# A change to a kernel

A Trainium2 kernel in Tile. Each change is traced through the code before it is run; then its result is given, and at the end why.

## The inputs

From the reference program:

~~~python
D_MODEL = 1024
BATCH = 1
SEQ = 512
DEPTH = 2
POOL_WINDOWS = (2, 4, 8, 16)
N_POOL_GROUPS = len(POOL_WINDOWS)
POOL_WIDTH = D_MODEL
POOL_GROUP = POOL_WIDTH // N_POOL_GROUPS
SSD_EXPAND = 2
SSD_INNER = SSD_EXPAND * D_MODEL
SSD_HEAD_DIM = 64
SSD_HEADS = SSD_INNER // SSD_HEAD_DIM
SSD_GROUPS = 4
SSD_HEADS_PER_GROUP = SSD_HEADS // SSD_GROUPS
SSD_STATE = 128
SSD_CONV = 5
SSD_CHUNK = 128
SSD_CONV_CH = SSD_INNER + 2 * SSD_GROUPS * SSD_STATE
N_BRANCHES = 2
D_FF = 2816
FFN_CONV = 3
ALPHA = (2 * DEPTH) ** 0.25
BETA = (8 * DEPTH) ** -0.25
LN_EPS = 1e-5
RMS_EPS = 1e-5
IN_SPLITS = (POOL_WIDTH, POOL_WIDTH + SSD_INNER, POOL_WIDTH + SSD_INNER + SSD_CONV_CH,
             POOL_WIDTH + SSD_INNER + SSD_CONV_CH + 2 * SSD_HEADS)
IN_COLS = IN_SPLITS[-1] + N_BRANCHES * D_MODEL
kernel_name = 'hybrid_pool_ssd_convffn_encoder'
_drawn_inputs = setup_inputs
def setup_inputs(seed: int = 0) -> dict:
    key = jax.random.key(seed)
    ks = jax.random.split(key, 21)
    nrm = lambda k, shp, sc: jax.random.normal(k, shp, jnp.float32) * sc
    L = DEPTH
    dt0 = jnp.exp(jax.random.uniform(ks[8], (L, 2, SSD_HEADS), jnp.float32,
                                     np.log(1e-3), np.log(1e-1)))
    return {
        'x': nrm(ks[0], (BATCH, SEQ, D_MODEL), 1.0),
        'w_in': nrm(ks[1], (L, D_MODEL, IN_COLS), D_MODEL ** -0.5),
        'pool_w': nrm(ks[2], (L, N_POOL_GROUPS, POOL_GROUP, POOL_GROUP), POOL_GROUP ** -0.5),
        'pool_scale': 1.0 + nrm(ks[3], (L, POOL_WIDTH), 0.02),
        'ssd_conv_w': nrm(ks[4], (L, SSD_CONV, SSD_CONV_CH), SSD_CONV ** -0.5),
        'ssd_conv_b': nrm(ks[5], (L, SSD_CONV_CH), 0.02),
        'a_log': jnp.log(jax.random.uniform(ks[6], (L, 2, SSD_HEADS), jnp.float32, 1.0, 16.0)),
        'dt_bias': dt0 + jnp.log(-jnp.expm1(-dt0)),
        'd_skip': 1.0 + nrm(ks[7], (L, SSD_HEADS), 0.02),
        'ssd_norm_g': 1.0 + nrm(ks[9], (L, SSD_INNER), 0.02),
        'w_ssd_proj': nrm(ks[10], (L, SSD_INNER, D_MODEL), SSD_INNER ** -0.5),
        'w_out': nrm(ks[11], (L, D_MODEL, D_MODEL), BETA * D_MODEL ** -0.5),
        'ln1_g': 1.0 + nrm(ks[12], (L, D_MODEL), 0.02),
        'ln1_b': nrm(ks[13], (L, D_MODEL), 0.02),
        'w_up': nrm(ks[14], (L, D_MODEL, 2 * D_FF), D_MODEL ** -0.5),
        'ffn_conv_w': nrm(ks[15], (L, FFN_CONV, 2 * D_FF), FFN_CONV ** -0.5),
        'ffn_conv_b': nrm(ks[16], (L, 2 * D_FF), 0.02),
        'w_down': nrm(ks[17], (L, D_FF, D_MODEL), BETA * D_FF ** -0.5),
        'ln2_g': 1.0 + nrm(ks[18], (L, D_MODEL), 0.02),
        'ln2_b': nrm(ks[19], (L, D_MODEL), 0.02),
    }
def setup_inputs(seed=0):
    import zlib
    import numpy as np
    out = dict(_drawn_inputs(seed))
    spreads = {}
    factors = {'pool_scale': 8.0,
     'ssd_conv_b': 6.519,
     'd_skip': 8.0,
     'ssd_norm_g': 8.0,
     'ffn_conv_b': 6.077}
    for name, (base, spread) in spreads.items():
        noise = np.random.default_rng([zlib.crc32(name.encode()), seed]).standard_normal(out[name].shape)
        drawn = base * np.exp(spread * noise) if base else spread * noise
        out[name] = __import__('jax').numpy.asarray(drawn.astype(out[name].dtype))
    for name, factor in factors.items():
        out[name] = (out[name] * factor).astype(out[name].dtype)
    return out
~~~

## The kernel

This version passes the check below. Parts that the changes do not touch are left out, as marked.

~~~python
from contextlib import ExitStack, nullcontext
from functools import partial
import concourse.bass as bass
import concourse.tile as tile
from concourse import mybir
from concourse.masks import make_identity
from concourse._compat import with_exitstack
F32 = mybir.dt.float32
F32R = mybir.dt.float32r
I32 = mybir.dt.int32
AF = mybir.ActivationFunctionType
ALU = mybir.AluOpType
PSUM = bass.MemoryType.PSUM
DRAM = bass.MemoryType.DRAM
P = 128
T = 512
D = 1024
KD = D // P
NCH = T // P
NL = 2
DFF = 2816
KF = DFF // P
ALPHA = (2 * NL) ** 0.25
EPS = 1e-5
WINDOWS = (2, 4, 8, 16)
OFF_Z = 1024
OFF_X = 3072
OFF_B = 5120
OFF_C = 5632
OFF_DT = 6144
OFF_G0 = 6208
OFF_G1 = 7232
NEG = -1.0e30
class WeightStream:
    def __init__(self, nc, tc, pool, plan, ahead, raw_bufs, bufs):
        self.nc, self.tc, self.pool = nc, tc, pool
        self.plan = plan
        self.subs = [(i, j) for i, r in enumerate(plan) for j in r["order"]]
        self.ahead = ahead
        self.raw_bufs, self.bufs = raw_bufs, bufs
        self.raw = {}
        self.raw_at = {}
        self.done = {}
        self.next_raw = 0
        self.next_sub = 0
        self.pos = 0
        self.seq = []
        self.extra = {}
    def set_order(self, seq):
        self.seq = seq
    def _load(self, i):
        r = self.plan[i]
        if i in self.raw_at:
            raw = self.raw_at[i]
        else:
            raw = self.pool.tile([P, 2048], F32, tag="wraw", name=f"wraw{i}",
                                 bufs=self.raw_bufs)
        off = 0
        for src in r["srcs"]:
            _, a, b = src.shape
            self.nc.sync.dma_start(
                raw[:, off : off + a * b].rearrange("p (a b) -> p a b", a=a), src
            )
            off += a * b
        self.raw[i] = raw
    def load(self, n):
        while self.next_raw < n:
            self._load(self.next_raw)
            self.next_raw += 1
    def _split(self, s):
        i, view = self.seq[s]
        self.load(i + 1)
        src = view(self.raw[i])
        _, a, b = src.shape
        if s in self.extra:
            pool, bufs = self.extra[s]
        else:
            pool, bufs = self.pool, self.bufs
        h = pool.tile([P, 1024], F32R, tag="wh", name=f"wh{s}", bufs=bufs)
        l = pool.tile([P, 1024], F32R, tag="wl", name=f"wl{s}", bufs=bufs)
        hv = h[:, : a * b].rearrange("p (a b) -> p a b", a=a)
        lv = l[:, : a * b].rearrange("p (a b) -> p a b", a=a)
        self.nc.scalar.copy(hv, src)
        self.nc.vector.tensor_tensor(lv, src, hv, op=ALU.subtract)
        self.done[s] = (hv, lv)
    def fill(self, n):
        with self.tc.high_priority():
            while self.next_sub < min(n, len(self.seq)):
                self._split(self.next_sub)
                self.next_sub += 1
    def get(self, ahead=None):
        self.fill(self.pos + 1 + (self.ahead if ahead is None else ahead))
        r = self.done.pop(self.pos)
        self.pos += 1
        return r
class StrassenWeights:
    def __init__(self, nc, w, pairs, sums):
        self.nc, self.pairs, self.sums = nc, pairs, sums
        self.blocks = w.rearrange("(k two p) (h c) -> two h p k c", two=2, h=2, p=P)
    def _put(self, t, src, op=None):
        dst = self.sums[:, :, t, :]
        if op is None:
            self.nc.gpsimd.dma_start(dst, src)
        else:
            self.nc.gpsimd.dma_start(dst, src, accum_op=op)
    def prepare(self, step):
        b, t = self.blocks, self.sums
        if step == 0:
            for n, (i, j) in enumerate(((0, 1), (0, 1), (1, 1), (1, 0))):
                self._put(n, b[i, j])
        elif step == 1:
            self._put(0, b[0, 0], ALU.add)
            self._put(1, b[1, 1], ALU.add)
        else:
            self._put(step, t[:, :, 0 if step == 2 else 2, :], ALU.add)
    def plan(self, first):
        n, b, t = self.pairs, self.blocks, self.sums
        raws, direct, sums = [], [], []
        def view(o, n=2):
            return lambda raw: raw[:, o : o + n * 512].rearrange("p (a b) -> p a b", a=n)
        for i in range(n):
            raws.append({"srcs": [b[0, 0, :, i : i + 1, :], b[1, 1, :, i : i + 1, :],
                                  t[:, i, 0:2, :]], "order": range(2)})
            direct.append((first + i, view(0)))
            sums.append((first + i, view(1024)))
        seq = []
        for i in range(n - 2):
            seq += [direct[i], sums[i]]
        seq += direct[-2:] + sums[-2:]
        lower, t2, t4 = [], [], []
        for i in range(0, n, 2):
            m = min(2, n - i)
            t2.append((first + len(raws), view(0, m)))
            lower.append((first + len(raws), view(m * 512, m)))
            raws.append({"srcs": [t[:, i : i + m, 2, :], b[1, 0, :, i : i + m, :]],
                         "order": range(2)})
        for i in range(0, n, 4):
            m = min(4, n - i)
            for k in range(0, m, 2):
                t4.append((first + len(raws), view(k * 512, min(2, m - k))))
            raws.append({"srcs": [t[:, i : i + m, 3, :]], "order": range(2)})
        for q in range(len(t2) - 2):
            seq += [t2[q], lower[q]]
        return raws, seq + t2[-2:] + lower[-2:] + t4
class Job:
    def __init__(self, gen, ready):
        self.gen, self.ready, self.done = gen, ready, False
class Background:
    def __init__(self):
        self.jobs = []
        self.now = 0
    def spawn(self, gen, delay=0):
        job = Job(gen, self.now + delay)
        self.jobs.append(job)
        return job
    def tick(self):
# ... lines 157 to 169 left out
    def finish(self, job):
        while not job.done:
            self.tick()
def weight_plan(l, w_in, pool_w, w_ssd_proj, w_out, w_up, w_down, down):
    raws, seq = [], []
    def rows(w, k0, k1, c0, c1):
        return w[l, k0 * P : k1 * P, c0:c1].rearrange("(k p) c -> p k c", p=P)
    def add(srcs, views):
        i = len(raws)
        raws.append({"srcs": srcs, "order": range(len(views))})
        return [(i, v) for v in views]
    def shaped(off, a, b):
        return lambda r: r[:, off : off + a * b].rearrange("p (a b) -> p a b", a=a)
    def cols(off, a, b, b0, b1):
        return lambda r: r[:, off : off + a * b].rearrange("p (a b) -> p a b", a=a)[:, :, b0:b1]
    def pair(w, c0):
        return add([rows(w, 0, KD, c0, c0 + 256)],
                   [cols(0, KD, 256, 0, 128), cols(0, KD, 256, 128, 256)])
    def ktiles(w, k0, k1, c0, n):
        return add([rows(w, k0, k1, c0, c0 + n)],
                   [shaped((k - k0) * n, 1024 // n, n) for k in range(k0, k1, 1024 // n)])
    def ssdp(g):
        r = []
        for half in range(2):
            c0 = half * 512
            r += add([rows(w_ssd_proj, 4 * g, 4 * g + 4, c0, c0 + 512)],
                     [cols(0, 4, 512, 0, 256), cols(0, 4, 512, 256, 512)])
        return r
    def bc(g):
        return add([rows(w_in, 0, KD, OFF_B + g * P, OFF_B + (g + 1) * P),
                    rows(w_in, 0, KD, OFF_C + g * P, OFF_C + (g + 1) * P)],
                   [shaped(0, KD, P), shaped(KD * P, KD, P)])
    def unit(u):
        return pair(w_in, OFF_X + 256 * u) + ktiles(w_in, 0, KD, OFF_Z + 256 * u, 256)
    def pooled(g):
        r = pair(w_in, 256 * g)
        r += pair(w_in, OFF_G0 + 256 * g)
        r += add([pool_w[l, g].rearrange("(k p) c -> p k c", p=P)], [shaped(0, 2, 256)])
        return r
    def gated(g):
        return pair(w_in, OFF_G1 + 256 * g)
    def tokens(w, kn):
        r = []
        for half in range(2):
            for k in range(0, kn, 4):
                r += ktiles(w, k, min(k + 4, kn), half * 512, 512)
        return r
    seq += add([rows(w_in, 0, KD, OFF_DT, OFF_DT + 64)], [shaped(0, KD, 64)])
    for g in range(4):
        seq += bc(g) + unit(2 * g) + unit(2 * g + 1)
        if g == 1:
            seq += pooled(0)
# ... lines 222 to 224 left out
    for g in (2, 3):
        seq += pooled(g) + gated(g)
    seq += tokens(w_out, KD)
    for j in range(0, KF, 2):
        a = pair(w_up, j * P)
        b = pair(w_up, DFF + j * P)
        seq += [a[0], b[0], a[1], b[1]]
    r, s = down.plan(len(raws))
    return raws + r, seq + s
@with_exitstack
def tile_hybrid_pool_ssd_convffn_encoder(
# ... lines 236 to 253 left out
    ffn_conv_b: bass.AP,
    w_down: bass.AP,
    ln2_g: bass.AP,
    ln2_b: bass.AP,
    out: bass.AP,
):
# ... lines 260 to 262 left out
    base = ctx.enter_context(tc.tile_pool(name="base", bufs=1))
    psa = ctx.enter_context(tc.tile_pool(name="psa", bufs=4, space=PSUM))
    psb = ctx.enter_context(tc.tile_pool(name="psb", bufs=4, space=PSUM))
    dram = ctx.enter_context(tc.tile_pool(name="dram", bufs=1, space=DRAM))
    def bank_a(name):
        return psa.tile([P, 512], F32, tag="a", name=name)
    def bank_b(name):
        return psb.tile([P, 512], F32, tag="b", name=name)
    ident = base.tile([P, P], F32, name="ident")
    make_identity(nc, ident)
    ones = base.tile([P, P], F32, name="ones")
    nc.gpsimd.memset(ones, 1.0)
    def triangle(name, pattern_step, channel, base_value):
        t = base.tile([P, P], F32, name=name)
        nc.gpsimd.affine_select(
            out=t, in_=ones, pattern=[[pattern_step, P]], compare_op=ALU.is_ge, fill=0.0,
            base=base_value, channel_multiplier=channel,
        )
        return t
    tri_f = triangle("tri_f", 1, -1, 0)
    tri_b = triangle("tri_b", -1, 1, 0)
    after = triangle("after", -1, 1, -1)
    before = triangle("before", 1, -1, -1)
    ctx.enter_context(tc.manual_schedule(engines={mybir.EngineType.PE}))
    raws, seq = [], []
    downs = [
        StrassenWeights(nc, w_down[l], KF // 2,
                        dram.tile([P, KF // 2, 4, 512], F32, name=f"wsum{l}"))
        for l in range(NL)
    ]
    for l in range(NL):
        r, s = weight_plan(l, w_in, pool_w, w_ssd_proj, w_out, w_up, w_down, downs[l])
        seq += [(i + len(raws), v) for i, v in s]
        raws += r
    wpool = ctx.enter_context(tc.tile_pool(name="wpool", bufs=1))
    ws = WeightStream(nc, tc, wpool, raws, 2, 2, 3)
    ws.set_order(seq)
    xts = {}
    def new_xt(tag):
        xts["h"] = base.tile([P, KD, T], F32R, tag="xth", name=f"xth{tag}")
        xts["l"] = base.tile([P, KD, T], F32R, tag="xtl", name=f"xtl{tag}")
    def mm3(ps, ah, al, bh, bl, first, last, resumed=False):
        mm = partial(nc.tensor.matmul, ps, skip_group_check=resumed)
        mm(lhsT=ah, rhs=bh, start=first, stop=False)
        mm(lhsT=ah, rhs=bl, start=False, stop=False)
        mm(lhsT=al, rhs=bh, start=False, stop=last)
# ... lines 309 to 322 left out
    def queue_transposes(c, xc, tag):
        for k0 in (0, 4):
            xq.append(partial(transpose_x, c, k0, xc, tag))
    def param_rows(name, srcs):
        t = small.tile([P, P], F32, tag=name, name=f"{name}c")
        o = 0
        for s in srcs:
            nc.gpsimd.dma_start(t[o : o + s.shape[0], :], s)
            o += s.shape[0]
        return t, o
    def columns(tn):
        t, n = tn
        ps = bank_b("colp")
        nc.tensor.transpose(ps[:, :n], t[:n, :], ident[:n, :n])
        nc.vector.tensor_copy(t[:, :n], ps[:, :n])
    small = ctx.enter_context(tc.tile_pool(name="small", bufs=1))
    acd = [dram.tile([64, T], F32, name=f"acd{l}") for l in range(NL)]
    asp = [dram.tile([KF // 2, P, 3, 256], F32, name=f"asp{l}") for l in range(NL)]
    xsp = dram.tile([T, D], F32, name="xsp")
    bg = Background()
    xq = []
    def feature_tiles(name, n):
        tiles = []
        for i in range(n):
            wh, wl = ws.get()
            ps = bank_a(f"{name}{i}")
            for k in range(KD):
                mm3(ps[: wh.shape[2], :], wh[:, k, :], wl[:, k, :], xts["h"][:, k, :],
                    xts["l"][:, k, :], k == 0, k == KD - 1)
                if k % 2:
                    bg.tick()
            tiles.append(ps)
        return tiles
    def first_tiles(name, n, fresh=False):
        tiles = [bank_a(f"{name}{i}") for i in range(n)]
        def transpose_to(left):
            while len(xq) > left:
                done = xq.pop(0)()
            return done
        got = [ws.get(0)] if fresh else []
        with ExitStack() as order:
            for ins in (last_load, *transpose_to(5)) if fresh else transpose_to(5):
                order.enter_context(tc.issue_after(ins.ins))
            got += [ws.get() for _ in range(n - len(got))]
        for t0, before in (
            (0, {(0, n - 1): 4, (1, n - 2): 2, (1, n - 1): 1}), (256, {(0, n - 1): 0})
        ):
            for k0 in (0, 4):
                for i in range(n):
                    if (k0 // 4, i) in before:
                        transpose_to(before[k0 // 4, i])
                    wh, wl = got[i]
                    t = slice(t0, t0 + 256)
                    for k in range(k0, k0 + 4):
                        mm3(tiles[i][: wh.shape[2], t], wh[:, k, :], wl[:, k, :],
                            xts["h"][:, k, t], xts["l"][:, k, t], k == 0, k == KD - 1)
                    bg.tick()
        return tiles
    def conv(dst, ps, taps, bias):
        mid = len(taps) // 2
        nc.scalar.activation(dst, ps, AF.Identity, bias=bias, scale=taps[mid])
        for j, tap in enumerate(taps):
            s = j - mid
            if s == 0:
                continue
            o0, o1 = max(0, -s), T - max(0, s)
            nc.vector.scalar_tensor_tensor(
                dst[:, o0:o1], ps[:, o0 + s : o1 + s], tap, dst[:, o0:o1],
                op0=ALU.mult, op1=ALU.add,
            )
    def rsqrt(pool, v, name):
        n = v.shape[1]
        i = pool.tile([P, n], I32, tag="rsi", name=f"rsi{name}", bufs=2)
        t = pool.tile([P, n], F32, tag="rst", name=f"rst{name}", bufs=2)
        nc.vector.tensor_scalar(i, v.bitcast(I32), 1, None, op0=ALU.arith_shift_right)
        nc.vector.tensor_scalar(i, i, -1.0, float(0x5F3759DF), op0=ALU.mult, op1=ALU.add)
        y = i.bitcast(F32)
        for _ in range(3):
            nc.vector.tensor_tensor(t, y, y, op=ALU.mult)
            nc.vector.scalar_tensor_tensor(t, t, -0.5, v, op0=ALU.mult, op1=ALU.mult)
            nc.vector.scalar_tensor_tensor(y, t, 1.5, y, op0=ALU.add, op1=ALU.mult)
        return y
    class Norm:
        def __init__(self, name, xcs, lnp, gt, bt, finish, final):
            self.name, self.xcs, self.lnp, self.gt, self.bt = name, xcs, lnp, gt, bt
            self.finish, self.final = finish, final
            self.sts = []
            for c in range(NCH):
                n = 4 if final and c == NCH - 1 else 2
                self.sts.append(lnp.tile([P, n, 6], F32, tag=f"st{c}", name=f"st{name}{c}"))
            self.eps = lnp.tile([P, 1], F32, tag="eps", name=f"eps{name}")
            nc.vector.memset(self.eps, EPS)
            self.warm = lnp.tile([P, 1], F32, tag="warm", name=f"warm{name}")
        def load_table(self):
            nc.scalar.activation(self.warm, self.eps, AF.Sqrt)
        def root(self, c, mv):
            v = mv[:, 1:2]
            r = self.lnp.tile([P, 3], F32, tag="root", name=f"root{self.name}{c}", bufs=2)
            y, t = r[:, 0:1], r[:, 1:2]
            nc.scalar.activation(t, v, AF.Sqrt, bias=self.eps)
            nc.vector.reciprocal(y, t)
            nc.vector.tensor_scalar(v, v, EPS, y, op0=ALU.add, op1=ALU.mult)
            nc.vector.tensor_scalar(t, v, y, -0.5, op0=ALU.mult, op1=ALU.mult)
            nc.vector.scalar_tensor_tensor(y, t, 1.5, y, op0=ALU.add, op1=ALU.mult)
            return y
        def add(self, c, c0, ps, first=False, last=False, op=ALU.add):
            c1 = c0 + ps.shape[1]
            xs = self.xcs[c][:, c0:c1]
            if first:
                nc.vector.scalar_tensor_tensor(xs, xs, ALPHA, ps, op0=ALU.mult, op1=op)
            else:
                nc.vector.tensor_tensor(xs, xs, ps, op=op)
            if last:
                self.stats(c, c0, c1)
        def stats(self, c, c0, c1):
            n = D // self.sts[c].shape[1]
            for o in range(c0, c1, n):
                nc.vector.bn_stats(self.sts[c][:, o // n, :], self.xcs[c][:, o : o + n])
        def norm(self, c, last):
            lnp, gt, bt, name = self.lnp, self.gt, self.bt, self.name
            with tc.high_priority():
                xc = self.xcs[c]
                mv = lnp.tile([P, 2], F32, tag="mv", name=f"mv{name}{c}", bufs=2)
# ... lines 446 to 459 left out
                )
                (nc.vector if last else nc.gpsimd).tensor_tensor(
                    x1, x1, bt[:, 512:], op=ALU.add
                )
                self.finish(c, xc)
    def token_projection(name, src_h, src_l, kn, norm):
        def project(ps, c, k, wh, wl):
            s = slice(c * P, (c + 1) * P)
            mm3(ps, src_h[k][:, s], src_l[k][:, s], wh, wl, k == 0, k == kn - 1)
        nblk, last_blocks, spare = kn // 2, 3, 3
        for i in range(spare):
            ws.extra[ws.pos + 2 * nblk - last_blocks + i] = (norm.lnp, spare)
        for half in range(2):
            banks = [
# ... lines 474 to 477 left out
            for b in range(nblk - tail):
                wh, wl = ws.get()
                for kk in range(2):
                    for c in range(NCH):
                        project(banks[c], c, 2 * b + kk, wh[:, kk, :], wl[:, kk, :])
            got = [ws.get(1 if half else None) for _ in range(tail)]
            for c in range(NCH):
                for b in range(tail):
                    wh, wl = got[b]
                    for kk in range(2):
                        project(banks[c], c, 2 * (nblk - tail + b) + kk,
                                wh[:, kk, :], wl[:, kk, :])
                    if half and c == NCH - 1 and xq and b < tail - 1:
                        xq.pop(0)()
                norm.add(c, half * 512, banks[c], True, True)
                if half:
                    norm.norm(c, False)
                elif c == 0:
                    norm.load_table()
    def strassen_projection(l, name, sw, tags, pool, spill, norm):
        n, final, lnp = sw.pairs, norm.final, norm.lnp
        scratch = [base.tile([P, KD, T], F32R, tag=t, name=f"{t}s{l}").bitcast(F32)
                   for t in ("xth", "xtl")]
        more = scratch[0].rearrange("p a b -> p (a b)").rearrange("p (s b) -> p s b", s=2)
        for i in range(ws.next_raw, ws.next_raw + n - 2):
            if (i - ws.next_raw) % 4 < 2:
                ws.raw_at[i] = more[:, i % 2]
        again = scratch[1].rearrange("p a b -> p (a b)")[:, : 5 * 768].rearrange(
            "p (s a b) -> p s a b", s=5, a=3)
        second = {}
        def fetch(i):
            nc.sync.dma_start(again[:, i % 5], spill[i])
        def cut(i):
            h = pool.tile([P, 4, 256], F32R, tag=f"ah{i}", name=f"{name}h{i}")
            lo = pool.tile([P, 4, 256], F32R, tag=f"al{i}", name=f"{name}l{i}")
            nc.scalar.copy(h[:, :3], again[:, i % 5])
            nc.vector.tensor_tensor(lo[:, :3], again[:, i % 5], h[:, :3], op=ALU.subtract)
            second[i] = (h, lo)
        def project(banks, cc, a, bn, bi, first, last, cols=slice(0, 512)):
            (h, lo), ai = a
            s = slice(cc * P, (cc + 1) * P)
            wh, wl = bn
            mm3(banks[cc][:, cols], h[:, ai, s], lo[:, ai, s], wh[:, bi, cols], wl[:, bi, cols],
                first, last, banks is xb)
        vb = [bank_b(f"{name}v{c}") for c in range(2)]
        yb = [bank_b(f"{name}y{c}") for c in range(2)]
        zb = [bank_a(f"{name}z{c}") for c in range(2)]
        xb = [bank_a(f"{name}x{c}") for c in range(2)]
        def both(banks, a, bn, bi, first, last):
            for cc in range(2):
                project(banks, cc, a, bn, bi, first, last)
        norm.load_table()
        for i in range(n - 2):
            d, s = ws.get(), ws.get()
            f = i == 0
            both(vb, (tags[i], 3), d, 1, f, False)
# ... lines 534 to 543 left out
            if i:
                cut(i - 1)
        d = [ws.get(), ws.get()]
        for i in (n - 2, n - 1):
            both(vb, (tags[i], 3), d[i - n + 2], 1, False, i == n - 1)
# ... lines 549 to 553 left out
        with tc.high_priority():
            for cc in range(2):
                norm.add(cc, 0, xb[cc], True)
        s = [ws.get(), ws.get()]
        for i in (n - 2, n - 1):
            both(yb, (tags[i], 1), s[i - n + 2], 0, False, i == n - 1)
# ... lines 560 to 566 left out
            norm.add(2 + cc, 0, zb[cc], True)
        nq = (n + 1) // 2
        def ks(q):
            return range(2 * q, min(2 * q + 2, n))
        for q in range(nq - 2):
            t2, b21 = ws.get(), ws.get()
            for k in ks(q):
                both(xb, (second[k], 2), t2, k - 2 * q, False, False)
            for k in ks(q):
                both(vb, (second[k], 0), b21, k - 2 * q, k == 0, False)
            if q == 0:
                cut(n - 1)
        t2 = [ws.get(), ws.get()]
        for q in (nq - 2, nq - 1):
            for k in ks(q):
                both(xb, (second[k], 2), t2[q - nq + 2], k - 2 * q, False, k == n - 1)
        with tc.high_priority():
            for cc in range(2):
                norm.add(cc, 512, xb[cc], op=ALU.subtract)
                norm.add(2 + cc, 512, xb[cc], op=ALU.subtract)
            if final:
                norm.add(3, 256, xb[1][:, 256:512])
        for cc in range(2):
            norm.stats(cc, 512, 1024)
        b21 = [ws.get(), ws.get()]
        for cc in range(2):
            for q in (nq - 2, nq - 1):
# ... lines 594 to 599 left out
        tail = 3
        ws.extra[ws.pos + nq - tail] = (lnp, 1)
        wb = [None, bank_a(f"{name}w")] if final else None
        left, right = slice(0, 256), slice(256, 512)
        for q in range(nq - tail):
            t4 = ws.get()
            for k in ks(q):
                for cc in range(2):
                    if final and cc:
                        project(xb, cc, (second[k], 1), t4, k - 2 * q, False, False, left)
                        project(wb, cc, (second[k], 1), t4, k - 2 * q, k == 0, False, right)
                    else:
                        project(xb, cc, (second[k], 1), t4, k - 2 * q, False, False)
        got = [ws.get(1) for _ in range(tail)]
        if not final:
            new_xt(f"f{l}")
        for cc in range(2):
            last = final and cc
            for cols in (left, right) if last else (slice(0, 512),):
                banks = wb if last and cols is right else xb
                for b in range(tail):
                    q = nq - tail + b
# ... lines 622 to 631 left out
    xip = xin_ctx.enter_context(tc.tile_pool(name="xip", bufs=1, side="right"))
    with tc.high_priority():
        for c in range(NCH):
            xc = xip.tile([P, D], F32, tag=f"x{c}", name=f"xi{c}")
            if c in (1, 2):
                ws.load(c)
            last_load = nc.sync.dma_start(xc, x_in[c * P : (c + 1) * P, :])
            queue_transposes(c, xc, "i")
    edge = base.tile([P, 4, 2, 8], F32, name="edge")
    for gi, w in enumerate(WINDOWS):
        half = w // 2
        for t in range(half):
            nc.gpsimd.memset(edge[:, gi, 0, t : t + 1], 1.0 / (t + half))
            nc.gpsimd.memset(edge[:, gi, 1, t : t + 1], 1.0 / (w - t))
    for l in range(NL):
        fw = ffn_conv_w[l].rearrange("j (t p) -> (j t) p", p=P)
# ... lines 648 to 656 left out
        dtb = small.tile([P, 64], F32, tag="dtb", name=f"dtb{l}")
        nc.gpsimd.dma_start(dtb, dt_bias[l].rearrange("d h -> (d h)").partition_broadcast(P))
        nea = small.tile([P, 64], F32, tag="nea", name=f"nea{l}")
        nc.gpsimd.dma_start(nea, a_log[l].rearrange("d h -> (d h)").partition_broadcast(P))
        dsk = small.tile([P, 32], F32, tag="dsk", name=f"dsk{l}")
        nc.gpsimd.dma_start(dsk, d_skip[l].partition_broadcast(P))
        def xbc_taps(ft):
            return [pcw[:, j * 24 + ft : j * 24 + ft + 1] for j in range(5)]
        def xbc_bias(ft):
            return pcb[:, ft : ft + 1]
        mix = ExitStack()
        accp = mix.enter_context(tc.tile_pool(name=f"accp{l}", bufs=1))
        acc = accp.tile([P, KD, T], F32, name=f"acc{l}")
        dt_ctx = ExitStack()
        ssd_ctx = ExitStack()
        sp = ssd_ctx.enter_context(tc.tile_pool(name=f"sp{l}", bufs=1))
        def conv_silu(ps, ft, name, tag="cv", bufs=2):
            cv = sp.tile([P, T], F32, tag=tag, name=name, bufs=bufs)
            conv(cv, ps, xbc_taps(ft), xbc_bias(ft))
            nc.scalar.activation(cv, cv, AF.Silu)
            return cv
        def transpose_tokens(src, name):
            ps = bank_b(name)
            for c in range(NCH):
                nc.tensor.transpose(
                    ps[:, c * P : (c + 1) * P], src[:, c * P : (c + 1) * P], ident
                )
            return ps.rearrange("p (c n) -> p c n", c=NCH)
        grp = {}
        def make_bc(g, tiles):
            bt = conv_silu(tiles[0], 16 + g, f"bt{l}_{g}")
            ct = sp.tile([P, T], F32, tag="ct", name=f"ct{l}_{g}", bufs=2)
            conv(ct, tiles[1], xbc_taps(20 + g), xbc_bias(20 + g))
            nc.scalar.activation(ct, ct, AF.Silu)
            return bg.spawn(bc_job(g, bt, ct), 10)
        def bc_job(g, bt, ct):
            btok = sp.tile([P, NCH, P], F32, tag="btok", name=f"btok{l}_{g}", bufs=2)
            nc.scalar.copy(btok, transpose_tokens(bt, f"btp{l}_{g}"))
            yield 1
            ps = bank_b(f"scp{l}_{g}")
            for c in range(NCH):
                s = slice(c * P, (c + 1) * P)
                nc.tensor.matmul(ps[:, s], lhsT=bt[:, s], rhs=ct[:, s], start=True, stop=True)
            sct = sp.tile([P, T], F32, tag="sct", name=f"sct{l}_{g}", bufs=2)
            nc.scalar.copy(sct, ps)
            yield 1
            grp[g] = (ct, btok, sct)
        dts = {}
        def dt_job(ps):
            raw = dtp.tile([64, T], F32, tag="dtraw", name=f"dtraw{l}")
# ... lines 707 to 714 left out
            def t(name, keep=False):
                if keep:
                    return small.tile(shp, F32, tag=name, name=f"{name}{l}")
                return dtp.tile(shp, F32, tag=name, name=f"{name}{l}")
# ... lines 719 to 755 left out
            rows = dtp.tile([64, T], F32, tag="acr", name=f"acr{l}")
# ... lines 757 to 792 left out
            tot = small.tile([P, 2, 2, 32], F32, tag="tot", name=f"tot{l}")
# ... lines 794 to 800 left out
        def x_job(u, i, cv, xtok):
            nc.scalar.copy(
                xtok[:, :, i * P : (i + 1) * P], transpose_tokens(cv, f"xt{l}_{u}_{i}")
            )
            yield 1
        def unit(u):
            nm = f"{l}_{u}"
            xtok = sp.tile([P, NCH, 256], F32, tag="xtok", name=f"xtok{nm}", bufs=2)
            xjobs = []
            for i in range(2):
                (xps,) = feature_tiles(f"xp{nm}_{i}_", 1)
                cv = conv_silu(xps, 2 * u + i, f"xc{nm}_{i}")
                xjobs.append(bg.spawn(x_job(u, i, cv, xtok), 11))
            zs = sp.tile([P, NCH, 256], F32, tag="zs", name=f"zs{nm}", bufs=3)
            wz = [ws.get() for _ in range(2)]
            for cc in range(2):
                ps = bank_a(f"zp{nm}_{cc}")
                for ci in range(2):
                    c = 2 * cc + ci
                    s = slice(c * P, (c + 1) * P)
                    for k in range(KD):
                        wh, wl = wz[k // 4]
                        mm3(ps[:, ci * 256 : (ci + 1) * 256], xts["h"][:, k, s], xts["l"][:, k, s],
                            wh[:, k % 4, :], wl[:, k % 4, :], k == 0, k == KD - 1)
                        if k % 4 == 3:
                            bg.tick()
                nc.scalar.activation(
                    zs[:, 2 * cc : 2 * cc + 2, :],
                    ps.rearrange("p (c n) -> p c n", c=2), AF.Silu,
                )
            return bg.spawn(unit_job(u, xtok, zs, xjobs), 1)
        ytiles = {}
        heads_done = [0]
        def heads_job():
# ... lines 835 to 838 left out
            def decay(h):
                m = sp.tile([P, 2, T], F32, tag="m", name=f"m{l}_{h}", bufs=3)
# ... lines 841 to 882 left out
        def unit_job(u, xtok, zs, xjobs):
# ... lines 884 to 889 left out
            def hb(tile_, c0, c1, d, h0=4 * u, nh=4):
                return tile_[:, c0:c1, d * 32 + h0 : d * 32 + h0 + nh][:, :, :, None].broadcast_to(
                    [P, c1 - c0, nh, 64]
                )
            def h4(ap):
                return ap.rearrange("p c (h q) -> p c h q", q=64)
            xw = sp.tile([P, 2, 3, 256], F32, tag="xw", name=f"xw{nm}")
# ... lines 897 to 902 left out
            y = sp.tile([P, NCH, 256], F32, tag="y", name=f"y{nm}")
# ... lines 904 to 911 left out
            for i in range(1, 4):
# ... lines 913 to 918 left out
                s_new = sp.tile([P, 512], F32, tag="st", name=f"s{nm}_{i}", bufs=3)
# ... lines 920 to 933 left out
            for c in (1, 2, 0, 3):
                ps = bank_b(f"yop{nm}_{c}")
                yo = sp.tile([P, 2, 256], F32, tag="yo", name=f"yo{nm}_{c}", bufs=2)
# ... lines 937 to 962 left out
        def norm(g, yth, ytl):
            ss = sp.tile([P, NCH, 2], F32, tag="ss", name=f"ss{l}_{g}", bufs=2)
            for i in range(2):
                for c in range(NCH):
                    sq = sp.tile([P, 256], F32, tag="yo", name=f"sq{l}_{g}_{i}_{c}", bufs=2)
# ... lines 968 to 970 left out
            rs = sp.tile([P, NCH], F32, tag="rs", name=f"rs{l}_{g}", bufs=2)
# ... lines 972 to 997 left out
        def ssd_project(g, yth, ytl):
            for j2 in range(4):
                wh, wl = ws.get()
                for ji in range(2):
                    j = 2 * j2 + ji
                    ps = bank_a(f"spp{l}_{g}_{j}")
                    for k in range(4):
                        s = slice(ji * P, (ji + 1) * P)
                        mm3(ps, wh[:, k, s], wl[:, k, s], yth[:, k, :], ytl[:, k, :],
                            k == 0, k == 3)
                        if k % 2:
# ... lines 1009 to 1014 left out
        def new_yt(g):
            pool = accp
            yts[g] = (
                pool.tile([P, 4, T], F32R, tag="yth", name=f"yth{l}_{g}"),
                pool.tile([P, 4, T], F32R, tag="ytl", name=f"ytl{l}_{g}"),
            )
            return yts[g]
        def pooling(g):
# ... lines 1023 to 1026 left out
            for i in range(2):
                nm = f"{l}_{g}_{i}"
                u = pp.tile([P, T + 16], F32, tag="u", name=f"u{nm}", bufs=1)
# ... lines 1030 to 1032 left out
                s = pp.tile([P, T + 16], F32, tag="us", name=f"us{nm}", bufs=1)
                src, n, span = u, T + 16, 1
                while span < w:
                    n -= span
                    nc.vector.tensor_tensor(s[:, :n], src[:, :n], src[:, span : span + n], op=ALU.add)
                    src, span = s, span * 2
                win = s[:, 8 - half : 8 - half + T]
                pd = pp.tile([P, T], F32, tag="pd", name=f"pd{nm}", bufs=1)
# ... lines 1041 to 1053 left out
                h = pp.tile([P, T], F32R, tag="ph", name=f"ph{nm}", bufs=2)
                lo = pp.tile([P, T], F32R, tag="pl", name=f"pl{nm}", bufs=2)
                nc.scalar.copy(h, pd)
                nc.vector.tensor_tensor(lo, pd, h, op=ALU.subtract)
                ph.append(h)
                pl.append(lo)
            gp = []
            for j in range(2):
                (gps,) = feature_tiles(f"g0p{l}_{g}_{j}", 1)
                t = pp.tile([P, T], F32, tag="gp", name=f"gp{l}_{g}_{j}", bufs=4)
                nc.scalar.activation(t, gps, AF.Sigmoid)
                gp.append(t)
            wh, wl = ws.get()
            pps = []
            for j in range(2):
                ps = bank_a(f"pop{l}_{g}_{j}")
                for k in range(2):
                    s = slice(j * P, (j + 1) * P)
                    mm3(ps, wh[:, k, s], wl[:, k, s], ph[k], pl[k], k == 0, k == 1)
                bg.tick()
                pps.append(ps)
            for j in range(2):
                pc = 40 + 2 * g + j
# ... lines 1077 to 1080 left out
        def gate1(g):
            g1 = []
            for j in range(2):
                (gps,) = feature_tiles(f"g1p{l}_{g}_{j}", 1)
                t = pp.tile([P, T], F32, tag="g1", name=f"g1{l}_{g}_{j}", bufs=2)
                nc.scalar.activation(t, gps, AF.Sigmoid)
                g1.append(t)
            return g1
        ujobs = []
        for g in range(4):
            if g == 0:
                t3 = first_tiles(f"dbc{l}_", 3, l == 0)
                for tn in prows:
                    columns(tn)
                if l == 0:
                    xin_ctx.close()
                else:
                    xctx.close()
                dtp = dt_ctx.enter_context(
                    tc.tile_pool(name=f"dtp{l}", bufs=1, side="right"))
                dt_ready = bg.spawn(dt_job(t3[0]))
                bg.spawn(heads_job())
                bg.tick()
                make_bc(0, t3[1:])
            else:
                make_bc(g, feature_tiles(f"bc{l}_{g}_", 2))
            downs[l].prepare(g)
            ujobs.append(unit(2 * g))
            ujobs.append(unit(2 * g + 1))
            if g == 0:
                bg.finish(dt_ready)
                pp_ctx = ExitStack()
                pp = pp_ctx.enter_context(tc.tile_pool(name=f"pp{l}", bufs=1, side="right"))
            if g == 1:
                p0 = pooling(0)
            if g > 0:
                bg.finish(ujobs[2 * g - 1])
                ssd_project(g - 1, *yts[g - 1])
        mh, ml = [], []
        def merge(g, gp, g1):
            for i in range(2):
                j = 2 * g + i
                nc.gpsimd.tensor_tensor(g1[i], g1[i], acc[:, j, :], op=ALU.mult)
                nc.vector.tensor_tensor(g1[i], g1[i], gp[i], op=ALU.add)
                h = mp.tile([P, T], F32R, tag=f"mh{j}", name=f"mh{l}_{j}")
                lo = mp.tile([P, T], F32R, tag=f"ml{j}", name=f"ml{l}_{j}")
                nc.scalar.copy(h, g1[i])
                nc.vector.tensor_tensor(lo, g1[i], h, op=ALU.subtract)
                mh.append(h)
                ml.append(lo)
        p1 = pooling(1)
        g10 = gate1(0)
        bg.finish(ujobs[7])
        ssd_ctx.close()
        mp = mix.enter_context(tc.tile_pool(name=f"mp{l}", bufs=1))
# ... lines 1136 to 1143 left out
        xp = xctx.enter_context(tc.tile_pool(name=f"xp{l}", bufs=1, side="right"))
        xcs = []
        xsrc = x_in if l == 0 else xsp
        for c in range(NCH):
            xc = xp.tile([P, D], F32, tag=f"x{c}", name=f"x{l}_{c}")
            nc.gpsimd.dma_start(xc, xsrc[c * P : (c + 1) * P, :])
            xcs.append(xc)
        def bcast(pool, name, src):
            t = pool.tile([P, D], F32, tag=name, name=f"{name}{l}")
            nc.gpsimd.dma_start(t, src.partition_broadcast(P))
            return t
        g1t, b1t = bcast(mp, "lng", ln1_g[l]), bcast(mp, "lnb", ln1_b[l])
        new_xt(f"m{l}")
        token_projection(f"op{l}_", mh, ml, KD, Norm(
            f"op{l}_", xcs, mp, g1t, b1t,
            lambda c, xc: queue_transposes(c, xc, f"m{l}"), False,
# ... lines 1160 to 1162 left out
        fp = ffn.enter_context(tc.tile_pool(name=f"fp{l}", bufs=1))
        ft_ctx = ExitStack()
        ft = ft_ctx.enter_context(tc.tile_pool(name=f"ft{l}", bufs=2))
        sums = []
        def ffn_taps(i):
            r = [pf0[:, i : i + 1], pf0[:, 44 + i : 45 + i], pf1[:, i : i + 1]]
            return r, pf1[:, 44 + i : 45 + i]
        first = first_tiles(f"fu{l}_", 3)
        for j in range(KF):
            if len(first) >= 2:
                gps, vps = first[:2]
                first = first[2:]
            elif len(first) == 1:
                gps, vps = first[0], feature_tiles(f"fv{l}_{j}", 1)[0]
                first = []
            else:
                gps, vps = feature_tiles(f"fg{l}_{j}", 2)
            cg = ft.tile([P, T], F32, tag="cg", name=f"cg{l}_{j}")
            cv = ft.tile([P, T], F32, tag="cvv", name=f"cvv{l}_{j}")
            conv(cg, gps, *ffn_taps(j))
            conv(cv, vps, *ffn_taps(KF + j))
            nc.scalar.activation(cg, cg, AF.Gelu)
            i = j // 2
            if j % 2 == 0:
                q = ft.tile([P, 4, 256], F32, tag="q", name=f"q{l}_{i}", bufs=1)
                a21 = ft.tile([P, 256], F32, tag="a21", name=f"a21{l}_{i}", bufs=1)
                nc.gpsimd.tensor_tensor(q[:, 0], cv[:, :256], cg[:, :256], op=ALU.mult)
                nc.gpsimd.tensor_tensor(a21, cv[:, 256:], cg[:, 256:], op=ALU.mult)
                continue
            r = ft.tile([P, 3, 256], F32, tag="r", name=f"r{l}_{i}")
            nc.gpsimd.tensor_tensor(r[:, :2].rearrange("p a t -> p (a t)"), cv, cg, op=ALU.mult)
            nc.vector.tensor_tensor(q[:, 1], a21, r[:, 1], op=ALU.subtract)
            nc.vector.tensor_tensor(q[:, 2], q[:, 0], a21, op=ALU.subtract)
            nc.vector.tensor_tensor(r[:, 2], q[:, 1], q[:, 0], op=ALU.subtract)
            nc.vector.tensor_tensor(q[:, 3], r[:, 0], r[:, 2], op=ALU.add)
            nc.gpsimd.dma_start(asp[l][i], r)
            h = fp.tile([P, 4, 256], F32R, tag=f"ah{i}", name=f"ah{l}_{i}")
            lo = fp.tile([P, 4, 256], F32R, tag=f"al{i}", name=f"al{l}_{i}")
            nc.scalar.copy(h, q)
            nc.vector.tensor_tensor(lo, q, h, op=ALU.subtract)
            sums.append((h, lo))
        ft_ctx.close()
        lnp = ffn.enter_context(tc.tile_pool(name=f"lnp{l}", bufs=1))
        g2t, b2t = bcast(lnp, "lng2", ln2_g[l]), bcast(lnp, "lnb2", ln2_b[l])
        def finish(c, xc):
            rows = slice(c * P, (c + 1) * P)
            if l == NL - 1:
                nc.sync.dma_start(y_out[rows, :512], xc[:, :512])
                q = nc.scalar if c == NCH - 1 else nc.sync
                q.dma_start(y_out[rows, 512:], xc[:, 512:])
            else:
                nc.sync.dma_start(xsp[rows, :], xc)
                queue_transposes(c, xc, f"f{l}")
# ... lines 1216 to 1221 left out
_INS = ['x', 'w_in', 'pool_w', 'pool_scale', 'ssd_conv_w', 'ssd_conv_b', 'a_log', 'dt_bias',
        'd_skip', 'ssd_norm_g', 'w_ssd_proj', 'w_out', 'ln1_g', 'ln1_b', 'w_up', 'ffn_conv_w',
        'ffn_conv_b', 'w_down', 'ln2_g', 'ln2_b']
_OUTS = [((1, 512, 1024), 'float32')]
def kernel(**inputs):
# ... lines 1227 to 1233 left out
    for name in _INS:
        a = _np.ascontiguousarray(inputs[name])
        arrays[f"in_{name}_dram"] = a
        args.append(nc.dram_tensor(f"in_{name}_dram", a.shape, _mybir.dt.from_np(a.dtype), kind="ExternalInput").ap())
    for i, (shape, dtype) in enumerate(_OUTS):
        dt = _mybir.dt.from_np(_np.dtype(dtype))
        args.append(nc.dram_tensor(f"out_{i}_dram", shape, dt, kind="ExternalOutput").ap())
# ... lines 1241 to 1246 left out
~~~

## The check

Each version is built for the chip and then run in the instruction-level simulator with its race detector on. The run must end, and the outputs must be finite and agree with the reference within bounds. A version can fail by a data race, a semaphore race, a deadlock, NaN or inf, wrong values, a read of memory that it has not written, or a refusal by the build. The simulator fills memory that was never written with NaN and refuses most reads of bytes that still belong to an earlier tile. Tile gives a tile its slot at its first write; tiles of one tag take their slots in the order in which the code first writes them, while other ready work may be reordered; a deadlock over slots is found when the kernel is built.

## Change 1, to the kernel above

~~~diff
--- before.py
+++ after.py
@@ -40,6 +40,7 @@
         self.raw_bufs, self.bufs = raw_bufs, bufs
         self.raw = {}
         self.raw_at = {}
+        self.cut_at = {}
         self.done = {}
         self.next_raw = 0
         self.next_sub = 0
@@ -72,12 +73,12 @@
         self.load(i + 1)
         src = view(self.raw[i])
         _, a, b = src.shape
-        if s in self.extra:
-            pool, bufs = self.extra[s]
+        if s in self.cut_at:
+            h, l = self.cut_at[s]
         else:
-            pool, bufs = self.pool, self.bufs
-        h = pool.tile([P, 1024], F32R, tag="wh", name=f"wh{s}", bufs=bufs)
-        l = pool.tile([P, 1024], F32R, tag="wl", name=f"wl{s}", bufs=bufs)
+            pool, bufs = self.extra.get(s, (self.pool, self.bufs))
+            h = pool.tile([P, 1024], F32R, tag="wh", name=f"wh{s}", bufs=bufs)
+            l = pool.tile([P, 1024], F32R, tag="wl", name=f"wl{s}", bufs=bufs)
         hv = h[:, : a * b].rearrange("p (a b) -> p a b", a=a)
         lv = l[:, : a * b].rearrange("p (a b) -> p a b", a=a)
         self.nc.scalar.copy(hv, src)
@@ -94,33 +95,33 @@
         self.pos += 1
         return r
 class StrassenWeights:
-    def __init__(self, nc, w, pairs, sums):
-        self.nc, self.pairs, self.sums = nc, pairs, sums
+    def __init__(self, nc, dram, l, w, pairs):
+        self.nc, self.pairs = nc, pairs
+        self.t13 = dram.tile([P, pairs, 2, 512], F32, name=f"t13_{l}")
+        self.t2 = dram.tile([P, pairs, 512], F32, name=f"t2_{l}")
+        self.t4 = dram.tile([P, pairs, 512], F32, name=f"t4_{l}")
         self.blocks = w.rearrange("(k two p) (h c) -> two h p k c", two=2, h=2, p=P)
-    def _put(self, t, src, op=None):
-        dst = self.sums[:, :, t, :]
-        if op is None:
+        b, t1, t3 = self.blocks, self.t13[:, :, 0, :], self.t13[:, :, 1, :]
+        self.steps = [
+            (t1, b[0, 1]), (t3, b[0, 1]), (self.t2, b[1, 1]), (self.t4, b[1, 0]),
+            (t1, b[0, 0], ALU.add), (t3, b[1, 1], ALU.add),
+            (self.t2, t1, ALU.add), (self.t4, self.t2, ALU.add),
+        ]
+    def prepare(self, step):
+        dst, src, *op = self.steps[step]
+        if op:
+            self.nc.gpsimd.dma_start(dst, src, accum_op=op[0], max_dma_last_dim=2048)
+        else:
             self.nc.gpsimd.dma_start(dst, src)
-        else:
-            self.nc.gpsimd.dma_start(dst, src, accum_op=op)
-    def prepare(self, step):
-        b, t = self.blocks, self.sums
-        if step == 0:
-            for n, (i, j) in enumerate(((0, 1), (0, 1), (1, 1), (1, 0))):
-                self._put(n, b[i, j])
-        elif step == 1:
-            self._put(0, b[0, 0], ALU.add)
-            self._put(1, b[1, 1], ALU.add)
-        else:
-            self._put(step, t[:, :, 0 if step == 2 else 2, :], ALU.add)
     def plan(self, first):
-        n, b, t = self.pairs, self.blocks, self.sums
+        n, b = self.pairs, self.blocks
+        self.first = first
         raws, direct, sums = [], [], []
         def view(o, n=2):
             return lambda raw: raw[:, o : o + n * 512].rearrange("p (a b) -> p a b", a=n)
         for i in range(n):
             raws.append({"srcs": [b[0, 0, :, i : i + 1, :], b[1, 1, :, i : i + 1, :],
-                                  t[:, i, 0:2, :]], "order": range(2)})
+                                  self.t13[:, i, :, :]], "order": range(2)})
             direct.append((first + i, view(0)))
             sums.append((first + i, view(1024)))
         seq = []
@@ -132,13 +133,13 @@
             m = min(2, n - i)
             t2.append((first + len(raws), view(0, m)))
             lower.append((first + len(raws), view(m * 512, m)))
-            raws.append({"srcs": [t[:, i : i + m, 2, :], b[1, 0, :, i : i + m, :]],
+            raws.append({"srcs": [self.t2[:, i : i + m, :], b[1, 0, :, i : i + m, :]],
                          "order": range(2)})
         for i in range(0, n, 4):
             m = min(4, n - i)
             for k in range(0, m, 2):
                 t4.append((first + len(raws), view(k * 512, min(2, m - k))))
-            raws.append({"srcs": [t[:, i : i + m, 3, :]], "order": range(2)})
+            raws.append({"srcs": [self.t4[:, i : i + m, :]], "order": range(2)})
         for q in range(len(t2) - 2):
             seq += [t2[q], lower[q]]
         return raws, seq + t2[-2:] + lower[-2:] + t4
@@ -286,9 +287,7 @@
     ctx.enter_context(tc.manual_schedule(engines={mybir.EngineType.PE}))
     raws, seq = [], []
     downs = [
-        StrassenWeights(nc, w_down[l], KF // 2,
-                        dram.tile([P, KF // 2, 4, 512], F32, name=f"wsum{l}"))
-        for l in range(NL)
+        StrassenWeights(nc, dram, l, w_down[l], KF // 2) for l in range(NL)
     ]
     for l in range(NL):
         r, s = weight_plan(l, w_in, pool_w, w_ssd_proj, w_out, w_up, w_down, downs[l])
@@ -499,9 +498,9 @@
         scratch = [base.tile([P, KD, T], F32R, tag=t, name=f"{t}s{l}").bitcast(F32)
                    for t in ("xth", "xtl")]
         more = scratch[0].rearrange("p a b -> p (a b)").rearrange("p (s b) -> p s b", s=2)
-        for i in range(ws.next_raw, ws.next_raw + n - 2):
-            if (i - ws.next_raw) % 4 < 2:
-                ws.raw_at[i] = more[:, i % 2]
+        for i in range(n):
+            if i % 4 > 1:
+                ws.raw_at[sw.first + i] = more[:, i % 2]
         again = scratch[1].rearrange("p a b -> p (a b)")[:, : 5 * 768].rearrange(
             "p (s a b) -> p s a b", s=5, a=3)
         second = {}
@@ -576,6 +575,9 @@
                 both(vb, (second[k], 0), b21, k - 2 * q, k == 0, False)
             if q == 0:
                 cut(n - 1)
+        parts = base.tile([P, 4, 1024], F32R, tag="xth", name=f"xthp{l}")
+        for i in range(2):
+            ws.cut_at[ws.pos + 4 + i] = (parts[:, 2 * i], parts[:, 2 * i + 1])
         t2 = [ws.get(), ws.get()]
         for q in (nq - 2, nq - 1):
             for k in ks(q):
@@ -1104,9 +1106,9 @@
                 make_bc(0, t3[1:])
             else:
                 make_bc(g, feature_tiles(f"bc{l}_{g}_", 2))
-            downs[l].prepare(g)
-            ujobs.append(unit(2 * g))
-            ujobs.append(unit(2 * g + 1))
+            for u in (2 * g, 2 * g + 1):
+                ujobs.append(unit(u))
+                downs[l].prepare(u)
             if g == 0:
                 bg.finish(dt_ready)
                 pp_ctx = ExitStack()
~~~

### Trace

1. The diff, hunk by hunk.
 - `WeightStream.__init__` gains the dict `cut_at`.
 - `_split` takes `h, l` from `cut_at[s]` if present, else from a pool as before through `extra.get`.
 - `StrassenWeights` owns three DRAM tiles, `t13` [128,11,2,512], `t2` and `t4` [128,11,512], in place of one [128,11,4,512]. Its eight `steps` replace the four-way `prepare`, and accumulating DMAs gain `max_dma_last_dim=2048`.
 - `plan` stores `self.first` and reads the new tiles.
 - `downs` is built with the new signature.
 - `raw_at` is keyed by `sw.first + i` for `i % 4 > 1` instead of by `ws.next_raw`.
 - A new tile `parts`, tag `xth`, serves as cut buffers for two subs.
 - `prepare(u)` runs after each `unit(u)`, eight times a layer.

2. `cut_at` is an empty dict until `strassen_projection` fills it, so every other sub goes to `self.extra.get(s, (self.pool, self.bufs))`, the same pair as the removed if/else. With `cut_at` hit, `pool` is not needed later in `_split`. Closed.

3. Are the four sums the same?
 - Step 0 writes t1 = b01, step 1 t3 = b01, step 2 t2 = b11, step 3 t4 = b10.
 - Step 4 gives t1 = b01 + b00, step 5 t3 = b01 + b11, step 6 t2 = b11 + t1, step 7 t4 = b10 + t2.
 - The old code put index 0 and 1 from b01 with b00 and b11 added, index 2 = b11 + index 0, index 3 = b10 + index 2.
 - The sums match, and step 6 comes after step 4, step 7 after step 6.
 The loop `for u in (2 * g, 2 * g + 1)` over g = 0..3 gives 0..7, each step once. Closed.

4. Shapes. `t13[:, :, 0, :]` is [128,11,512]; `b[0, 1]` is "p k c" = [128,11,512] from 2816 = 11·2·128 rows and 2·512 columns. `t2` and `t4` are the same shape. `dst, src, *op` unpacks both two- and three-tuples. All are fp32, and the accumulate is issued from gpsimd, as the Trainium skill's DMA page requires of per-element accumulation.

5. Does the new contiguous layout break the accumulate? In step 7 both sides are contiguous, 5632 elements a row, where the old tensor had runs of 512. The DMA page gives the accumulate unit 2048 elements at most. `max_dma_last_dim=2048` is set on exactly the accumulating DMAs; 5632 = 4·1408, so a cut within that bound exists. Whether the builder takes that argument cannot be seen in printed lines; its unit, elements or bytes (512 fp32), allows an even cut either way. No fault shown.

6. Order of the accumulates. The DMA page warns that an accumulate beside another access of the same bytes loses writes and that a shared queue does not order them. Step 4 on t1 follows step 0 on t1; step 6 reads t1 and rewrites t2; step 7 reads t2. These are tiles of the `dram` pool, so Tile records RAW, WAR and WAW and places a completion wait for each. Splitting into three tiles removes no true dependence. Closed by the tiles being tracked.

7. DRAM names: `t13_0`, `t2_0`, `t4_0`, then `_1`. Could both layers share a one-buffer tag? `triangle` assigns four simultaneously live tiles to one variable `t` in a `bufs=1` pool with differing `name`, so the name separates them. Distinct names, distinct tags.

8. `plan` sources. Raw i < 11: 512 + 512 + 2·512 = 2048 columns, views at 0 and 1024. Six t2 raws: m = 2 gives 1024 + 1024, last m = 1 gives 512 + 512. Three t4 raws: 4, 4, 3 rows of 512. Unchanged sizes, and t13 keeps t1 at index 0, t3 at index 1. `_load` of these follows the FFN in program order, well after step 7.

9. `self.first` in `plan(len(raws))`. Inside `weight_plan`, `raws, seq = [], []` are local, and the caller adds the offset: `seq += [(i + len(raws), v) for i, v in s]`. So layer 0's `first` is the true index, but layer 1's lacks layer 0's raw count and equals layer 0's. Is that a failure? In layer 1 the keys `sw.first + i` name raws loaded in layer 0; `load` only advances `next_raw`, so those keys are never consulted. Layer 1's down raws all take tag `wraw`, two slots. That costs overlap, not correctness, if two slots suffice.

10. Two slots in layer 1. Sequence: direct[i], sums[i] for 0..8, then direct[9], direct[10], sums[9], sums[10]. Raw 10 needs raw 8's slot, freed by the split of sums[8], which comes earlier. Raw 11 needs raw 9's slot, freed by sums[9], earlier. t2[4], t2[5], lower[4], lower[5] hold two raws. Never three live: no cycle from slots. `fetch` shares the sync queue; its call sites are left out, but `second` is consumed in printed lines only in the later phase, where raws used `wraw` already.

11. Layer 1's `scratch[0]` (`xths1`) is then never written: `more` is only sliced into dead entries. A tile takes its slot at first write, so it takes none, and `xthp1` follows `xthm1`. Nothing reads `more`, hence no NaN.

12. Layer 0. After the last FFN `get` (ahead 2) direct[0] and sums[0] are split, so `next_raw` = first + 1. The former keys were +1, +2, +5, +6, +9; now +2, +3, +6, +7, +10. None is loaded yet. Buffers: 0,1 `wraw`; 2 → more[0], 3 → more[1]; 4,5 `wraw`; 6,7 more; 8,9 `wraw`; 10 → more[0]; 11 on `wraw`. Raw 6 overwrites raw 2 after sums[2], a tracked WAR. Raw 9 and 10 coexist in different places. Closed.

13. `cut_at` positions. After four q trips, `ws.pos` is t2[4]; +1 t2[5], +2 lower[4], +3 lower[5], +4 t4[0], +5 t4[1]. The previous `get` filled through pos + 2, so `next_sub` = pos + 2: +4 and +5 are not yet split. They split at the two b21 gets. Both views are 2·512 = 1024, which fills `parts[:, 0..3]` exactly. `h` and `l` are F32R slices, the dtype the matmul had.

14. Slot of `parts`. [128,4,1024] of 4 bytes is 16,384 bytes, as is [128,8,512]: no growth. `scratch[0]`'s last reader is the split of sums[10], before lower and t2 are used. In layer 0 `xthf0` is next on the tag; it is created after `got`, and its transposes come after the t4[0..2] matmuls for q = 0..2 that read `parts`. Those matmuls need nothing from `xthf0`. No cycle.

15. `wh` pool with three buffers: t4[0], t4[1] no longer draw on it; t4[3] is `extra` at pos + 6 − 3, still three past t4[0]. `got` holds t4[3..5], of which t4[4], t4[5] and one sub of the next layer fill three slots. Fewer allocations than before.

16. Weighing. No fault was found; the layer-local `first` in layer 1 only wastes a buffer. The riskiest access is the write of `parts` into the `xth` slot, closed by `ws.pos + 4 + i` lying beyond `next_sub` and by raw 10's last read coming earlier. Remaining doubts are the new DMA argument and the unwritten tile. The forecast is that the version passes.

Verdict before the run: it passes the check (chance of passing: 82 in 100).

### Result

The version passed the check. It also gave the right result on a Trainium2 chip.

## Why change 1 passed

A near version was refused by the build:

~~~text
AssertionError: dma_start(accum_op=add): each DMA descriptor would accumulate 5632 source elements, over the DGE compute engine's limit of 2048 (NEURON_ISA_TPB_DMA_MAX_CCE_ELEMENT); on TRN2 such a descriptor aborts, hangs or returns wrong sums. Pass max_dma_last_dim=8192 (bytes) or smaller to split the rows.
  line 1244, in kernel: tile_hybrid_pool_ssd_convffn_encoder(tc, *args)
  line 1111, in tile_hybrid_pool_ssd_convffn_encoder: downs[l].prepare(u)
  line 113, in prepare: self.nc.gpsimd.dma_start(dst, src, accum_op=op[0])
~~~

From that version to this one:

~~~diff
--- before.py
+++ after.py
@@ -111,5 +111,5 @@
         dst, src, *op = self.steps[step]
         if op:
-            self.nc.gpsimd.dma_start(dst, src, accum_op=op[0])
+            self.nc.gpsimd.dma_start(dst, src, accum_op=op[0], max_dma_last_dim=2048)
         else:
             self.nc.gpsimd.dma_start(dst, src)
@@ -496,12 +496,11 @@
     def strassen_projection(l, name, sw, tags, pool, spill, norm):
         n, final, lnp = sw.pairs, norm.final, norm.lnp
-        scratch = [base.tile([P, KD, T], F32R, tag=t, name=f"{t}s{l}")
+        scratch = [base.tile([P, KD, T], F32R, tag=t, name=f"{t}s{l}").bitcast(F32)
                    for t in ("xth", "xtl")]
-        more = scratch[0].rearrange("p a b -> p (a b)").rearrange("p (s b) -> p s b", s=4)
+        more = scratch[0].rearrange("p a b -> p (a b)").rearrange("p (s b) -> p s b", s=2)
         for i in range(n):
             if i % 4 > 1:
-                ws.raw_at[sw.first + i] = more[:, 2 * (i % 2) : 2 * (i % 2) + 2].rearrange(
-                    "p s b -> p (s b)").bitcast(F32)
-        again = scratch[1].bitcast(F32).rearrange("p a b -> p (a b)")[:, : 5 * 768].rearrange(
+                ws.raw_at[sw.first + i] = more[:, i % 2]
+        again = scratch[1].rearrange("p a b -> p (a b)")[:, : 5 * 768].rearrange(
             "p (s a b) -> p s a b", s=5, a=3)
         second = {}
@@ -577,6 +576,7 @@
             if q == 0:
                 cut(n - 1)
+        parts = base.tile([P, 4, 1024], F32R, tag="xth", name=f"xthp{l}")
         for i in range(2):
-            ws.cut_at[ws.pos + 4 + i] = (more[:, 2 * i], more[:, 2 * i + 1])
+            ws.cut_at[ws.pos + 4 + i] = (parts[:, 2 * i], parts[:, 2 * i + 1])
         t2 = [ws.get(), ws.get()]
         for q in (nq - 2, nq - 1):
~~~

The place most likely to break is the last accumulate, `(self.t4, self.t2, ALU.add)`. Splitting the old `[P, KF // 2, 4, 512]` tensor makes `t2` and `t4` separate `[P, pairs, 512]` tiles, so each partition row is one contiguous run of 11 · 512 = 5632 fp32 elements. In the old layout, a slice at index `t` had runs of 512, which kept every descriptor small.

The near version issued `dma_start(dst, src, accum_op=op[0])` without a bound, and the build refused it: 5632 source elements per descriptor against 2048. The printed steps point to step 7; step 6 reads `t1`, whose runs are still 512.

This version adds `max_dma_last_dim=2048`. The message gives that argument's unit as bytes, so pieces are at most 512 fp32 elements, and 22,528 bytes make 11 of them. The deciding rule is in the message, and a skill page also gives 2048 as the accumulate unit's maximum element count on trn2.

The refusal came first, so the near version's other differing lines were not run.

The trace in hindsight. Step 5 decided it: it found the 5632-element contiguous row, the 2048 limit and the argument that bounds it. It left open whether the builder takes the argument and in which unit. The passing build settles the first, and the message the second: bytes.

Two steps have a false detail. Step 8 says that `_load` of the down raws "follows the FFN in program order", but the gets run two subs ahead, so the first of these raws is loaded within the last FFN iteration, as step 12 implies; that is still well after step 7 of `prepare`. Step 14 says "t4[0..2] matmuls for q = 0..2 that read `parts`"; `for i in range(2)` gives `parts` to t4[0] and t4[1] only, so q = 0 and 1. The ordering it argues for stands.

Step 10 rested partly on `fetch` call sites that are left out. Its slot recount, and the layer-local `first` of step 9, agree with the code. The pass also settles the tile of step 11 that is never written in layer 1.

To carry over. When a DRAM tensor used by accumulating DMAs is split into separate tiles, recompute the contiguous run per descriptor and check that it stays within 2048 elements or that `max_dma_last_dim`, in bytes, cuts it.
